# A change to a kernel

A Trainium2 kernel in raw Bass. Each change is traced through the code before it is run; then its result is given, and at the end why.

## The inputs

From the reference program:

~~~python
D_MODEL = 1024
BATCH = 1
SEQ = 512
DEPTH = 2
DEC_BATCH = 8
DEC_SEQ = 8
PAST_LEN = 256
PAGE_SIZE = 128
HEAD_DIM = 64
CONV_K = 4
RMS_EPS = 1e-6
MLP_HIDDEN = 4 * D_MODEL
QUERY_BLOCK = 128
N_AB = (DEPTH + 1) // 2
N_CD = DEPTH // 2
SSM_HEADS = D_MODEL // 64
SSM_HEAD_DIM = 64
SSM_INNER = SSM_HEADS * SSM_HEAD_DIM
SSM_GROUPS = 2
SSM_STATE = 128
SSM_CONV_DIM = SSM_INNER + 2 * SSM_GROUPS * SSM_STATE
SSM_CHUNK = 128
NSA_HEADS = D_MODEL // 64
NSA_KV_HEADS = 2
NSA_REP = NSA_HEADS // NSA_KV_HEADS
NSA_BLOCK = 64
NSA_TOPK = 16
NSA_WINDOW = 512
NSA_CMP_HIDDEN = 256
GDN_HEADS = D_MODEL // 128
GDN_HEAD_DIM = 128
GDN_WIDTH = GDN_HEADS * GDN_HEAD_DIM
GDN_CHUNK = 64
DIL_PATTERNS = ((128, 1), (512, 4), (2048, 16))
DIL_GROUPS = len(DIL_PATTERNS)
DIL_HEADS_PER_GROUP = 8
AB_IN = SSM_INNER + SSM_CONV_DIM + SSM_HEADS + NSA_HEADS * HEAD_DIM + 6 * NSA_KV_HEADS * HEAD_DIM + 3 * NSA_HEADS
AB_MIX = SSM_INNER + NSA_HEADS * HEAD_DIM
NEG = -1e30
~~~

The reference program's inputs, by name, type and shape:

~~~text
x_prompt: float32 [1, 512, 1024]
x_sample: float32 [8, 8, 1024]
cache_ssm_conv: float32 [1, 8, 3, 1536]
state_ssm: float32 [1, 8, 16, 64, 128]
cache_nsa_kv: float32 [1, 20, 128, 4, 2, 64]
cache_nsa_win_kv: float32 [1, 8, 256, 2, 2, 64]
cache_gdn_conv: float32 [1, 8, 3, 3072]
state_gdn: float32 [1, 8, 8, 128, 128]
cache_dil0_kv: float32 [1, 8, 128, 2, 8, 64]
cache_dil1_kv: float32 [1, 8, 256, 2, 8, 64]
cache_dil2_kv: float32 [1, 8, 256, 2, 8, 64]
page_table: int32 [8, 2]
norm_mix_pre: float32 [2, 1024]
norm_mix_post: float32 [2, 1024]
norm_mlp_pre: float32 [2, 1024]
norm_mlp_post: float32 [2, 1024]
mlp_w1: float32 [2, 1024, 4096]
mlp_w2: float32 [2, 4096, 1024]
ab_w_in: float32 [1, 1024, 4416]
ab_w_out: float32 [1, 2048, 1024]
ssm_conv_w: float32 [1, 4, 1536]
ssm_conv_b: float32 [1, 1536]
ssm_dt_bias: float32 [1, 16]
ssm_a_log: float32 [1, 16]
ssm_d: float32 [1, 16]
ssm_norm_w: float32 [1, 1024]
nsa_pe_k: float32 [1, 64, 64]
nsa_pe_v: float32 [1, 64, 64]
nsa_ck_w1: float32 [1, 4096, 256]
nsa_ck_w2: float32 [1, 256, 64]
nsa_cv_w1: float32 [1, 4096, 256]
nsa_cv_w2: float32 [1, 256, 64]
cd_w_in: float32 [1, 1024, 8720]
cd_w_out: float32 [1, 1536, 1024]
gdn_conv_w: float32 [1, 4, 3072]
gdn_dt_bias: float32 [1, 8]
gdn_a_log: float32 [1, 8]
gdn_norm_w: float32 [1, 128]
~~~

## The kernel

This version passes the check below. Parts that the changes do not touch are left out, as marked.

~~~python
from contextlib import ExitStack, contextmanager
import numpy as np
import concourse.bass as bass
from concourse import mybir
F32 = mybir.dt.float32
F32R = mybir.dt.float32r
I32 = mybir.dt.int32
ALU = mybir.AluOpType
ACT = mybir.ActivationFunctionType
AX = mybir.AxisListType
P = 128
D = 1024
KT = D // P
# ... lines 14 to 18 left out
TOK = SEQ + TS
HALF = TOK // 2
# ... lines 21 to 29 left out
SH = 16
SCONV = 1536
NH = 16
REP = 8
# ... lines 34 to 41 left out
SBLK = PAST // HD
# ... lines 43 to 57 left out
class Chain:
    def __init__(self, eng, sem):
        self.eng, self.sem, self.n = eng, sem, 0
# ... lines 61 to 94 left out
    K.at = {}
# ... lines 96 to 162 left out
    K.chunks = plan
    K.end, K.split_at, K.split_chunks = [], [], []
# ... lines 165 to 171 left out
    K.hi_sent = K.lo_sent = 0
    wide = set()
    for layer in range(2):
        wide |= set(range(K.at["mix", layer] + 6, K.at["mlp", layer] + 4 * MLP_ROUNDS))
    wide |= set(range(K.at["gz"], K.at["gz"] + 3))
    K.high_slot, K.high_free, held = [], [], {}
# ... lines 178 to 231 left out
    act.activation(ss, ss, ACT.Ln, scale=1.0 / n, bias=K.eps[0:ss.shape[0], :]).then_inc(link, 1)
    act.wait_ge(link, 1)
    return act.activation(ss, ss, ACT.Exp, scale=-0.5)
def half_of(b):
    return slice(b * HALF, (b + 1) * HALF)
# ... lines 237 to 360 left out
def wide_matmuls(K, pe, W, t, bank, half, ks=range(KT // 2)):
# ... lines 362 to 381 left out
def project(nc, K, name, units, masks=None, sync=None, early=(), ahead=0, wide_ahead=0):
# ... lines 383 to 455 left out
def initialise(nc, K):
    with ExitStack() as ctx:
        def tmp(name, shape, dt=I32):
            return ctx.enter_context(nc.sbuf_tensor(name, shape, dt))
# ... lines 460 to 468 left out
        with stage(nc, "iota_done", "dve_link", "x_zero") as (block, iota_done, dve_link, x_zero):
# ... lines 470 to 483 left out
            def _(pool):
                pool.memset(K.eps[:], EPS).then_inc(x_zero, 1)
                pool.memset(K.ones[:], 1.0).then_inc(x_zero, 1)
# ... lines 487 to 526 left out
class SampleMasks:
    def __init__(self, nc, ctx, rows, groups):
        self.rows, self.groups = rows, groups
        self.own, self.own2, self.own3 = (ctx.enter_context(nc.sbuf_tensor(f"i{rows}_own{i}", [P, 15, NS], I32)) for i in range(3))
        self.step = ctx.enter_context(nc.sbuf_tensor(f"i{rows}_row", [P, 1], I32))
        self.drawn, self.link = (ctx.enter_context(nc.semaphore(f"{n}{rows}")) for n in ("own_drawn", "own_link"))
# ... lines 533 to 560 left out
class LevelMasks:
    def __init__(self, nc, ctx):
        self.diff, self.xr, self.fi, self.pi, self.t1, self.t2, self.lo = (
            ctx.enter_context(nc.sbuf_tensor(f"l_{n}", [P, P], I32)) for n in ("diff", "xr", "fi", "pi", "t1", "t2", "lo"))
        self.drawn, self.link = (ctx.enter_context(nc.semaphore(n)) for n in ("level_drawn", "level_link"))
# ... lines 566 to 580 left out
class DilatedMasks:
    def __init__(self, nc, ctx):
        def tmp(name, shape):
            return ctx.enter_context(nc.sbuf_tensor(f"j_{name}", shape, I32))
        self.diff, self.t1, self.t2 = (tmp(n, [P, P]) for n in ("diff", "t1", "t2"))
        self.step, self.half = tmp("step", [P, 1]), tmp("half", [P, 1])
        self.key, self.kd, self.kd2 = (tmp(n, [P, PAST]) for n in ("key", "kd", "kd2"))
        self.hm = tmp("hm", [P, 2])
        self.sample = SampleMasks(nc, ctx, 1, ((0, 1), (1, 4), (2, 16)))
        self.drawn, self.link = (ctx.enter_context(nc.semaphore(n)) for n in ("dil_drawn", "dil_link"))
# ... lines 591 to 647 left out
def project_conv(nc, K, name, first, n_ch, HW, bias, SX, keep, work, state, qk=None, decays=None, ahead=0, levels=None):
# ... lines 649 to 654 left out
    before = K.end[first - 1] if first else 0
# ... lines 656 to 663 left out
    with stage(nc, f"{name}_raw", f"{name}_kept", f"{name}_tap", f"{name}_conv",
# ... lines 665 to 689 left out
        def _(pe):
# ... lines 691 to 695 left out
            for u in range(ahead // 2, n_ch + n_more):
# ... lines 697 to 702 left out
                if 0 <= u - 4 < n_sums:
# ... lines 704 to 708 left out
                    pe.matmul(K.PS[:, 7, 0:TS], K.ones[:], qk.RS[:, i, SEQ:TOK], start=True, stop=True).then_inc(summed, 1)
# ... lines 710 to 730 left out
        def roots(act, i0):
            logs_and_exps(act)
            for i in (i0, i0 + 2):
                x = qk.RS[:, i:i + 2, :]
                act.activation(x, x, ACT.Ln, scale=1.0, bias=K.eps[:]).then_inc(logged, 1)
            for i in (i0, i0 + 2):
                x = qk.RS[:, i:i + 2, :]
                act.wait_ge(logged, i // 2 + 1)
                act.activation(x, x, ACT.Exp, scale=-0.5).then_inc(rooted, 1)
        @block.scalar
        def _(act):
            if c:
                act.copy(in_halves(c.DTT[:, 0:TOK]), K.PS[0:SH, 6:8, 0:HALF]).then_inc(dt_out, 1)
            for u in range(n_ch):
# ... lines 745 to 752 left out
                act.copy(XC[:, u % 2, CONVK - 1:CONVK - 1 + HALF], K.PS[:, b, 0:HALF]).then_inc(raw_ready, 1)
                act.copy(XC[:, u % 2, CONVK - 1 + HALF:PW], K.PS[:, b + 1, 0:SEQ - HALF]).then_inc(raw_ready, 1)
                act.copy(s[:, :, CONVK - 1:], K.PS[:, b + 1, SEQ - HALF:HALF].rearrange("p (b s) -> p b s", b=NB)).then_inc(raw_ready, 1)
# ... lines 756 to 762 left out
                if 0 <= u - 1 < n_sums:
                    act.wait_ge(silu_done, u)
                    act.activation(qk.RS[:, u - 1, :], SX[:, u - 1, 0:TOK], ACT.Square).then_inc(squared, 1)
# ... lines 766 to 768 left out
                if c and u == 1:
                    act.wait_ge(exp_in, 1)
                    act.activation(c.sm[0][:], c.sm[0][:], ACT.Exp, scale=-1.0).then_inc(exp_out, 1)
# ... lines 772 to 855 left out
def units_ahead(K, pe, W, halves, pair=None):
# ... lines 857 to 877 left out
def ssm(nc, K, HW, rowp):
    NCH = SCONV // P
    with ExitStack() as ctx:
        def sb(name, shape):
            return ctx.enter_context(nc.sbuf_tensor(name, shape, F32))
# ... lines 883 to 903 left out
def ssd_tiles(nc, K, SX, Y, dt, la, dlast, acs, eacs, rowp, h0a):
    with ExitStack() as ctx:
        def sb(name, shape):
            return ctx.enter_context(nc.sbuf_tensor(name, shape, F32))
# ... lines 908 to 921 left out
        with ExitStack() as c2:
            UL = low[:, 0:1024].rearrange("p (s h n) -> p s h n", s=2, h=4)
            M = low[:, 1024:5120].rearrange("p (s h n) -> p s h n", s=2, h=SH)
            CB = c2.enter_context(nc.sbuf_tensor("d_CB", [P, 2, P], F32))
            ehl = c2.enter_context(nc.sbuf_tensor("d_ehl", [P, 2, SH], F32))
            with stage(nc, "tr_done", "x_copied", "ul_ready", "yd_ready", "tok_ready", "cb_done", "cb_masked", "r_done", "r_read",
# ... lines 928 to 1039 left out
                def _(act):
                    def rows(t):
# ... lines 1042 to 1045 left out
                        act.copy(xtok, K.PSF[:, 0:D]).then_inc(x_copied, 1)
                    def exps(t, hq):
# ... lines 1048 to 1050 left out
                        act.activation(m, m, ACT.Exp, scale=-1.0).then_inc(m_exp, 1)
                    def decay_masks(t):
                        for hq in range(4):
# ... lines 1054 to 1061 left out
                            act.activation(ehl[:, t % 2, 4 * hq:4 * hq + 4], R[:, :, P - 1], ACT.Exp).then_inc(r_read, 1)
# ... lines 1063 to 1071 left out
                def _(dve):
# ... lines 1073 to 1095 left out
                    def outputs(t):
# ... lines 1097 to 1100 left out
                        dve.tensor_tensor(Y[:, t, :], K.PSF[:, 2560:2560 + D], YD[:], ALU.add).then_inc(diag_read, 1)
# ... lines 1102 to 1106 left out
                    def state(t):
                        if t == 0:
                            dve.wait_ge(s_done, t + 1)
                            dve.tensor_copy(H[:], K.PSF[:, 1536:1536 + D]).then_inc(h_ready, 1)
                        else:
                            do(dve.tensor_tensor(heads(H[:]), heads(H[:]), bc(ehl[:, t % 2, :], 2, HD), ALU.mult))
                            dve.wait_ge(s_done, t + 1)
                            dve.tensor_tensor(H[:], H[:], K.PSF[:, 1536:1536 + D], ALU.add).then_inc(h_ready, 1)
# ... lines 1115 to 1135 left out
def ssd_sample(nc, K, Y, la, eacs, xdw, Btok, H, tmp, h0T, CTm, low, h0, request_state, chunk):
    HP = SH // 2
    GROUPS = 4
    with ExitStack() as ctx:
# ... lines 1140 to 1144 left out
        with stage(nc, "lax_ready", "bm_ready", "turned", "t_copied", "yoff_done", "cd_mm", "cd_ready", "s_mm", "s_read",
# ... lines 1146 to 1151 left out
            def _(act):
                for b in range(NB):
# ... lines 1154 to 1157 left out
                    if b == 0:
                        act.wait_ge(cd_mm, 1)
                        act.activation(cdv[:].rearrange("p q b -> p (q b)"), K.PS[:, 6, 0:HP * NB],
                                       ACT.Exp).then_inc(cd_ready, 1)
# ... lines 1162 to 1313 left out
def ssm_norm(nc, K, Y, chunk):
    with ExitStack() as ctx:
        SQ = ctx.enter_context(nc.sbuf_tensor("n_sq", [P, D], F32))
        ss = ctx.enter_context(nc.sbuf_tensor("n_ss", [P, TT], F32))
        nw = ctx.enter_context(nc.sbuf_tensor("n_w", [P, KT], F32))
        with stage(nc, "sq_done", "rs_link", "rs_done", "h_ready", "t_done", "yt_copied", "nw_in") as (
# ... lines 1320 to 1327 left out
            def _(act):
# ... lines 1329 to 1331 left out
                for t in range(TT):
                    if t:
                        act.wait_ge(sq_done, t)
                    act.activation(SQ[:], Y[:, t, :], ACT.Square, accum_out=ss[:, t:t + 1]).then_inc(sq_done, 1)
                inv_rms(act, K, ss[:], D, sq_done, TT, rs_link).then_inc(rs_done, 1)
                split_high(K, act, chunk + 1)
            @block.vector
            def _(dve):
                dve.wait_ge(rs_done, 1)
                dve.wait_ge(nw_in, 16)
                for t in range(TT + 1):
                    if t < TT:
                        dve.tensor_scalar(Y[:, t, :], Y[:, t, :], ss[:, t:t + 1], None, ALU.mult).then_inc(h_ready, 1)
# ... lines 1345 to 1368 left out
def nsa(nc, K):
    with ExitStack() as ctx:
        def sb(name, shape):
            return ctx.enter_context(nc.sbuf_tensor(name, shape, F32))
# ... lines 1373 to 1432 left out
        with ExitStack() as c2:
            pe_rows = c2.enter_context(nc.sbuf_tensor("a_pe", [32, 2, P], F32))
            w2 = c2.enter_context(nc.sbuf_tensor("a_w2", [P, 2, 2, HD], F32))
            rows = [c2.enter_context(nc.sbuf_tensor("a_rows", [P, 4096], F32)),
# ... lines 1437 to 1441 left out
def nsa_compress(nc, K, chunk, rows, pe_rows, w2, QT, KV, KTT, KCT, VC, VCZ, PCT, GT):
# ... lines 1443 to 1452 left out
    S = work[:, 1024:1536].rearrange("p (t h n) -> p t h n", t=NT, h=NH)
# ... lines 1454 to 1456 left out
    with stage(nc, "pe_turned", "k_turned", "k_copied", "turned", "t_copied", "hid_silu", "hid_turned", "hid_copied", "out_mm",
# ... lines 1458 to 1464 left out
        def _(act):
            def hidden(kv):
                act.wait_ge(K.mm, K.end[chunk + 4 * kv + 3])
# ... lines 1468 to 1472 left out
            act.activation(flat, flat, ACT.Exp, scale=SCALE).then_inc(exp_done, 1)
# ... lines 1474 to 1545 left out
        def _(dve):
# ... lines 1547 to 1572 left out
            for t in range(NT):
                ps = K.PS[:, 2, t * P:(t + 1) * P].rearrange("p (m g n) -> p g m n", m=REP, g=2)
# ... lines 1575 to 1603 left out
def nsa_prompt(nc, K, QT, KV, KTT, VCZ, PCT, GT, VC, GS):
    units = [(m, i, j) for m in range(REP) for i in range(NT) for j in range(2)]
    N = len(units)
    with ExitStack() as ctx:
        def sb(name, shape):
            return ctx.enter_context(nc.sbuf_tensor(name, shape, F32))
# ... lines 1610 to 1614 left out
        with stage(nc, "s_mm", "nm_ready", "exp_done", "r_ready", "p_even", "p_odd", "turned", "t_act", "t_dve", "pv_done",
# ... lines 1616 to 1697 left out
            def _(act):
# ... lines 1699 to 1704 left out
                for u in range(N):
# ... lines 1706 to 1711 left out
                    for g in range(2):
                        act.wait_ge(nm_ready, 2 * u + g + 1)
                        act.activation(E[:, u % 3, g, 0:L], E[:, u % 3, g, 0:L], ACT.Exp, scale=-1.0,
                                       bias=mx[:, u % 3, g:g + 1], accum_out=sm[:, u % 3, g:g + 1]).then_inc(exp_done, 1)
# ... lines 1716 to 1772 left out
def nsa_sample(nc, K, KV, KTT, KCT, GS):
# ... lines 1774 to 1777 left out
    with ExitStack() as ctx:
        def sb(name, shape):
            return ctx.enter_context(nc.sbuf_tensor(name, shape, F32))
# ... lines 1781 to 1790 left out
        with stage(nc, "k_turned", "k_copied", "c_mm", "c_ready", "c_exp", "s_mm", "nm_ready", "exp_done", "p_ready",
# ... lines 1792 to 1798 left out
            def _(pe):
# ... lines 1800 to 1812 left out
                def scores(b):
# ... lines 1814 to 1817 left out
                    for j, (new, old) in enumerate(((0, NS), (PAST, 0))):
                        bank = 2 + 2 * (b % 2) + j
                        pe.matmul(K.PS[:, bank, new:new + NS], request_queries(KV, b), KTT[:, j, t0:t0 + NS], start=True, stop=True)
                        pe.matmul(K.PS[:, bank, old:old + PAST], request_queries(KV, b), KTb[:, b % 2, j * PAST:(j + 1) * PAST],
# ... lines 1822 to 1856 left out
            def _(act):
# ... lines 1858 to 1863 left out
                for b in range(NB):
# ... lines 1865 to 1868 left out
                    for j in range(2):
                        act.wait_ge(nm_ready, 2 * b + j + 1)
                        act.activation(E[:, b % 4, cols[j]], E[:, b % 4, cols[j]], ACT.Exp, scale=-1.0, bias=mx[:, b, j:j + 1],
                                       accum_out=sm[:, b, j:j + 1]).then_inc(exp_done, 1)
                    if b == 0:
                        act.wait_ge(c_ready, 1)
                        act.activation(Pc[:], Pc[:], ACT.Exp, scale=SCALE).then_inc(c_exp, 1)
            @block.vector
            def _(dve):
# ... lines 1878 to 1886 left out
                def compressed_front():
                    dve.wait_ge(c_mm, 1)
                    ps = K.PS[:, 6, 256:256 + NB * SBLK].rearrange("p (b n) -> p b n", b=NB)
                    do(dve.tensor_reduce(mc[:], ps, AX.X, ALU.max))
                    dve.tensor_tensor(Pc[:], ps, bc(mc[:], 2, SBLK), ALU.subtract).then_inc(c_ready, 1)
# ... lines 1892 to 1918 left out
                for s in range(NB + 2):
# ... lines 1920 to 1925 left out
                    if s == 1:
                        compressed_back()
                    if 1 <= s <= NB:
                        back(s - 1)
# ... lines 1930 to 1937 stand in the diff
RS1, RS2 = (1, 3), (2, 4)
def chain_ones1(K, pe, C, b, need):
    pe.wait_ge(C.ss1, need)
    pe.matmul(K.PS[:, C.bank + b, 0:HALF], K.ones[:], K.SS1[:, b, :], start=True, stop=True).then_inc(C.ones, 1)
def chain_ones2(K, pe, C, b):
    pe.wait_ge(C.ss2, 7 * (b + 1))
    pe.matmul(K.PS[:, C.bank + b, 0:HALF], K.ones[:], K.SS2[:, b, :], start=True, stop=True).then_inc(C.ones, 1)
def chain_rms(K, act, C, b, n):
    rs = K.PS[:, C.bank + b, 0:HALF]
    act.wait_ge(C.ones, n)
    act.activation(rs, rs, ACT.Ln, scale=1.0 / D, bias=K.eps[:]).then_inc(C.link, 1)
# ... lines 1949 to 1971 stand in the diff
        act.wait_ge(C.x_new, i + 1)
        if i >= 4:
            j, kk = (i - 4) // KT, (i - 4) % KT
            act.wait_ge(C.ss2, 7 * j + max(kk, 1))
        act.activation(K.SQ2[:, i % 4, :], K.XT[:, k, half_of(b)], ACT.Square).then_inc(C.sq2, 1)
def chain_add(K, pool, C, b, ks=range(1, KT)):
# ... lines 1978 to 1985 left out
def chain_h(K, dve, C, b):
    x = half_of(b)
    dve.wait_ge(C.rs, RS2[b])
    dve.wait_ge(C.x_new, KT * (b + 1))
    for k in range(KT):
        dve.scalar_tensor_tensor(K.HT[:, k, x], K.XT[:, k, x], K.normT[:, C.pre, k:k + 1], K.PS[:, C.bank + b, 0:HALF],
                                 ALU.mult, ALU.mult).then_inc(C.h, 1)
def chain_high(K, act, C, b):
    x = half_of(b)
    for k in range(KT):
        act.wait_ge(C.h, KT * b + k + 1)
        act.copy(K.HH[:, k, x], K.HT[:, k, x]).then_inc(C.hh, 1)
def chain_low(K, pool, C, b):
    x = half_of(b)
    for k in range(KT):
        pool.wait_ge(C.hh, KT * b + k + 1)
        pool.tensor_tensor(K.HTr[:, k, x], K.HT[:, k, x], K.HH[:, k, x].bitcast(F32), ALU.subtract).then_inc(C.hl, 1)
def half_product(K, pe, out, wh, wl, c, b, C=None):
    x = half_of(b)
    n = 0
    for k in range(KT):
        if C is not None:
# ... lines 2008 to 2012 left out
def first_pair(K, pe, outs, wh, wl, C):
    x = half_of(0)
# ... lines 2015 to 2026 left out
def layer_tail(nc, K, layer, parts):
    NC, NA = len(parts), sum(parts)
    mix, up0 = K.at["mix", layer], K.at["mlp", layer]
    order = mlp_order()
    LAST = MLP_ROUNDS - 1
    before = K.end[mix - 1]
    pieces = [(o, None) for o in range(6)] + [(o, b) for b in range(2) for o in (6, 7)]
# ... lines 2034 to 2039 left out
    final_mm = K.end[up0 + 2 * order.index((False, LAST - 1))]
    def up_at(r, j):
        first = K.end[up0 + 2 * order.index((True, r)) - 1]
        return first + (4 + j if r == 0 else j) + 1
    def down_at(r, o):
        return K.end[up0 + 2 * order.index((False, r)) - 1] + o + 1
    with ExitStack() as ctx:
        def sb(name, shape, dt=F32):
            return ctx.enter_context(nc.sbuf_tensor(f"lt{layer}_{name}", shape, dt))
        def high_low(name, shape):
            at = -(-nc.sbuf_base // 32) * 32
# ... lines 2051 to 2061 stand in the diff
        def whole(r, j):
            return K.YT[:, 8 * (r % 2) + j + 4, 0:TOK]
        with stage(nc, "a_high", "a_low", "x_back", "relu_done", "sq_done", "high_done", "low_done", "acc_done", "z_out",
                   "turned", "y_act", "y_dve") as (
                block, a_high, a_low, x_back, relu_done, sq_done, high_done, low_done, acc_done, z_out,
# ... lines 2067 to 2073 stand in the diff
                if layer:
                    sp.dma_start(K.XT[:, :, 0:TOK], K.x_mid).then_inc(x_back, 16)
                fill_ring(K, sp, up0 + 2 * len(order) - 1 + RING)
                if layer == 0:
                    sp.wait_ge(Z.x_new, 2 * KT)
                    sp.dma_start(K.x_mid, K.XT[:, :, 0:TOK]).then_inc(K.x_in, 16)
# ... lines 2080 to 2088 left out
            def _(pe):
                def mix_product(o, b, c, W, first):
                    k0, kt = sum(parts[:c]), parts[c]
                    wh, wl = W
                    col, x = slice((o % 2) * P, (o % 2 + 1) * P), half_of(b)
                    for k in range(kt):
# ... lines 2095 to 2097 left out
                        for m, (w, y) in enumerate(((wh, AH), (wh, K.YTr), (wl, AH))):
                            last = pe.matmul(K.PS[:, 2 * (o % 3) + b, 0:HALF], w[:, k, col], y[:, k0 + k, x],
                                             start=(c == 0 and k == 0 and m == 0),
                                             stop=(c == NC - 1 and k == kt - 1 and m == 2), skip_group_check=True)
                    return last
                for q in range(3):
                    for c in range(NC):
# ... lines 2105 to 2111 stand in the diff
                                last.then_inc(K.mm, 1)
                        if c < NC - 1:
                            last.then_inc(K.mm, 1)
                for b in range(2):
                    for c in range(NC):
# ... lines 2117 to 2123 stand in the diff
                            if b == 1 and o == 6 and c == 0:
                                chain_ones1(K, pe, A, 0, 8)
                chain_ones2(K, pe, A, 0)
                chain_ones1(K, pe, A, 1, 10)
                first_pair(K, pe, [K.PS[:, j, 0:HALF] for j in range(2)], *split_wait(K, pe, up0), A)
                for j, b in up_halves[2:]:
# ... lines 2130 to 2132 left out
                    half_product(K, pe, K.PS[:, j, 0:HALF], wh, wl, slice((j % 2) * P, (j % 2 + 1) * P), b,
# ... lines 2134 to 2136 left out
                def up(r):
                    for half in range(2):
                        wh, wl = split_wait(K, pe, up0 + 2 * order.index((True, r)) + half)
                        for j in range(2):
# ... lines 2141 to 2143 left out
                            for b in range(2):
                                last = half_product(K, pe, K.PS[:, 2 * (u % 2) + b, 0:HALF], wh, wl, c, b)
# ... lines 2146 to 2150 left out
                def down(r):
                    pe.wait_ge(high_done, 4 * (r + 1))
                    pe.wait_ge(low_done, 4 * (r + 1))
                    for half in range(1 if r == LAST - 1 else 2):
                        wh, wl = split_wait(K, pe, up0 + 2 * order.index((False, r)) + half)
                        for o in range(4 * half, 4 * half + 4):
# ... lines 2157 to 2159 left out
                            for b in range(2):
                                last = down_product(r, o, half_of(b), K.PS[:, 4 + 2 * (v % 2) + b, 0:HALF], wh, wl)
# ... lines 2162 to 2166 left out
                for i, (r, o, b) in enumerate(final):
# ... lines 2168 to 2174 left out
                    down_product(r, o, half_of(b), K.PS[:, 4 + i % 4, 0:HALF], *Ws[n]).then_inc(K.mm, 1)
                    if (r, o, b) == (LAST - 1, KT // 2, 1):
                        chain_ones1(K, pe, Z, 0, KT)
                if layer == 0:
                    chain_ones2(K, pe, Z, 0)
                    chain_ones1(K, pe, Z, 1, 2 * KT)
                    pe.wait_ge(acc_done, final_acc + 22)
                    first_pair(K, pe, [K.PS[:, z_banks[i], 0:HALF] for i in range(2)], *split_wait(K, pe, gz), Z)
                    for i, (j, b) in enumerate(z_halves):
                        if i < 2:
# ... lines 2185 to 2192 stand in the diff
                        if (j, b) == (3, 0):
                            chain_ones2(K, pe, Z, 1)
# ... lines 2195 to 2201 stand in the diff
                        last.then_inc(K.mm, 1)
                else:
                    chain_ones1(K, pe, Z, 1, 2 * KT)
                    for t, n in TILES:
                        pe.wait_ge(Z.x_new, KT if t < 2 else 2 * KT)
# ... lines 2207 to 2209 left out
                        for k in range(KT):
                            o = 2048 + (t % 2) * D + k * P
                            last = pe.transpose(K.PSF[0:n, o:o + P], K.XT[:, k, t * P:t * P + n], K.ident[:])
                        last.then_inc(turned, 1)
            @block.scalar
            def _(act):
# ... lines 2216 to 2218 left out
                    split_high(K, act, mix + c)
                    for k in range(k0, k0 + kt):
                        act.copy(AH[:, k, :], K.YT[:, k, 0:TOK]).then_inc(a_high, 1)
                    k0 += kt
# ... lines 2223 to 2238 stand in the diff
                    else:
                        split_high(K, act, mix + (e // 2 + 1) * NC + NC - 1)
                    piece(e)
                split_high(K, act, up0)
                piece(6)
                piece(7)
                chain_rms(K, act, A, 0, 1)
# ... lines 2246 to 2253 left out
                def relu_half(j, b):
                    act.wait_ge(K.mm, K.end[up0 - 1] + 4 * b + j + 1)
                    act.activation(whole(0, j)[:, half_of(b)], K.PS[:, j, 0:HALF], ACT.Relu).then_inc(relu_done, 1)
                relu_half(0, 0)
                relu_half(1, 0)
                chain_rms(K, act, A, 1, 4)
# ... lines 2260 to 2280 left out
                                act.wait_ge(K.mm, down_at(r - 2, KT - 1))
                            act.activation(in_halves(whole(r, j)), both_halves(K, u % 2), ACT.Relu).then_inc(relu_done, 1)
                            if j % 2 == 0:
                                ahead(2 * i + half + 2)
# ... lines 2285 to 2293 stand in the diff
                if layer == 0:
                    chain_square(K, act, Z, 0, (0, 1))
                    for i in range(KT):
                        square_acc(KT + i)
                        if i + 2 < KT:
                            chain_square(K, act, Z, 0, (i + 2,))
# ... lines 2300 to 2302 left out
                    chain_rms_both(K, act, Z)
                    chain_high(K, act, Z, 0)
                    split_high(K, act, gz + 2)
                    chain_square(K, act, Z, 1, range(8))
                    chain_rms(K, act, Z, 1, 4)
                    chain_high(K, act, Z, 1)
                    for i, (j, b) in enumerate(z_halves):
                        act.wait_ge(K.mm, z_first + i + 1)
                        act.activation(K.YT[:, j, half_of(b)], K.PS[:, z_banks[i], 0:HALF], ACT.Silu).then_inc(z_out, 1)
# ... lines 2312 to 2314 left out
                    for j in (6, 7):
                        act.wait_ge(K.mm, z_first + j + 7)
                        b = 4 + 2 * (j % 2)
                        act.activation(in_halves(K.YT[:, j, 0:TOK]), K.PS[:, b:b + 2, 0:HALF], ACT.Silu).then_inc(z_out, 1)
                else:
                    for i in range(KT):
                        square_acc(KT + i)
                    chain_rms(K, act, Z, 1, 2)
                    for t, n in TILES:
                        act.wait_ge(turned, t + 1)
                        o = 2048 + (t % 2) * D
                        act.copy(YO[0:n, t, 0:512], K.PSF[0:n, o:o + 512]).then_inc(y_act, 1)
            @block.gpsimd
            def _(pool):
# ... lines 2329 to 2334 left out
                if layer == 0:
                    split_low(K, pool, gz - 1)
                    chain_add(K, pool, Z, 0)
                    split_low(K, pool, gz + 1)
                    chain_low(K, pool, Z, 0)
                    split_low(K, pool, gz + 2)
                    chain_low(K, pool, Z, 1)
                    split_low(K, pool, gz + 4)
                    pool.wait_ge(Z.hl, 2 * KT)
# ... lines 2344 to 2347 left out
            def _(dve):
                for k in range(NA):
                    dve.wait_ge(a_high, k + 1)
                    dve.tensor_tensor(K.YTr[:, k, 0:TOK], K.YT[:, k, 0:TOK], AH[:, k, :].bitcast(F32), ALU.subtract).then_inc(a_low, 1)
# ... lines 2352 to 2366 stand in the diff
                    dve.wait_ge(x_back, 16)
                chain_x(K, dve, A, 0, (0, 1))
                chain_x(K, dve, A, 0, (2, 3))
                sum_piece(8)
# ... lines 2371 to 2377 left out
                for i, (up, r) in enumerate(order):
# ... lines 2379 to 2388 left out
                    elif r < LAST:
                        for o in range(KT // 2 if r == LAST - 1 else KT):
# ... lines 2391 to 2393 left out
                            acc, ps = in_halves(ACC[:, o, :]), K.PS[:, b:b + 2, 0:HALF]
                            if r == 0:
                                dve.tensor_copy(acc, ps).then_inc(acc_done, 1)
                            else:
                                dve.wait_ge(acc_done, v + 1 - KT)
                                dve.tensor_tensor(acc, acc, ps, ALU.add).then_inc(acc_done, 1)
                def add_final(i):
                    r, o, b = final[i]
                    acc = ACC[:, o, half_of(b)]
                    dve.wait_ge(K.mm, final_mm + i + 1)
                    if r == LAST and o >= KT // 2:
                        dve.wait_ge(acc_done, final_acc + final.index((LAST - 1, o, b)) + 1)
                    else:
                        dve.wait_ge(acc_done, KT * r - KT + o + 1)
                    dve.tensor_tensor(acc, acc, K.PS[:, 4 + i % 4, 0:HALF], ALU.add).then_inc(acc_done, 1)
# ... lines 2409 to 2415 stand in the diff
                        dve.wait_ge(Z.ss1, i)
                        dve.tensor_tensor(K.SS1[:, b, :], K.SS1[:, b, :], sq, ALU.add).then_inc(Z.ss1, 1)
                for i, (r, o, b) in enumerate(final):
                    add_final(i)
# ... lines 2420 to 2422 left out
                    elif (o, b) == (KT // 2, 1):
                        sum_last(KT - 1)
                    if KT + 6 <= i < 2 * KT + 6:
                        chain_x(K, dve, Z, 0, (i - KT - 6,))
# ... lines 2427 to 2438 stand in the diff
                        dve.wait_ge(turned, t + 1)
                        o = 2048 + (t % 2) * D + 512
                        dve.tensor_copy(YO[0:n, t, 512:D], K.PSF[0:n, o:o + 512]).then_inc(y_dve, 1)
def gdn_cols(p):
    return [(i * 512, i * GW + p * 512, 512) for i in range(3)]
def gdn(nc, K):
    with ExitStack() as ctx:
        def sb(name, shape):
            return ctx.enter_context(nc.sbuf_tensor(name, shape, F32))
        C = Ctx()
        C.beta, C.gcum, C.dl, C.beg, C.g = (sb(f"g_{n}", [P, TT, GH]) for n in ("beta", "gc", "dl", "beg", "g"))
        C.nw = sb("g_nw", [P, 1])
# ... lines 2451 to 2454 left out
        K.QE = nc.alloc_sbuf_tensor_at("g_QE", [P, 2, 2, TOK], F32, offset=Q_HOME)
# ... lines 2456 to 2476 left out
def gdn_scalars(nc, K, chunk, C, HW):
    U = TT * GH
    with ExitStack() as ctx:
        def sb(name, shape):
            return ctx.enter_context(nc.sbuf_tensor(name, shape, F32))
# ... lines 2482 to 2489 left out
        with stage(nc, "rows_in", "conv_in", "conv_turned", "padded", "ba_out", "ba_turned", "exp_in", "exp_out", "g_ready", "cum_mm",
# ... lines 2491 to 2503 left out
            def _(act):
# ... lines 2505 to 2509 left out
                act.wait_ge(K.mm, K.end[chunk])
                act.copy(in_halves(BAT[:, 0:TOK]), K.PS[0:2 * GH, 4:6, 0:HALF]).then_inc(ba_out, 1)
# ... lines 2512 to 2515 left out
                act.activation(rowp[:, 0, :], rowp[:, 0, :], ACT.Exp).then_inc(exp_out, 1)
                act.wait_ge(exp_in, 1)
                act.activation(sm[0][:], sm[0][:], ACT.Exp, scale=-1.0).then_inc(exp_out, 1)
                split_high(K, act, chunk + 2)
                act.wait_ge(cum_out, 1)
                act.activation(dlf, dlf, ACT.Exp).then_inc(exp_out, 1)
                act.activation(eg[:], gcf, ACT.Exp).then_inc(exp_out, 1)
            @block.tensor
            def _(pe):
# ... lines 2525 to 2538 left out
                for t in range(TT):
                    pe.matmul(cum[:, t * GH:(t + 1) * GH], K.U5[:, t, :], C.g[:, t, :], start=True, stop=True)
                    last = pe.matmul(total[:, t * GH:(t + 1) * GH], K.ones[:] if t < NT else K.B8[:], C.g[:, t, :],
# ... lines 2542 to 2566 left out
def gdn_norm(nc, K, C, SX, high, N, h0, chunk):
# ... lines 2568 to 2570 left out
    with stage(nc, "squared", "summed", "logged", "rs_ready", "gated", "used") as (
# ... lines 2572 to 2580 left out
        def _(pe):
            W = split_wait(K, pe, chunk)
            units_ahead(K, pe, W, ((0, 0),))
            for i in range(N):
                pe.wait_ge(squared, i + 1)
                pe.matmul(K.PS[:, 4 + i, :], K.ones[:], RS[:, i, 0:SEQ], start=True, stop=True)
                pe.matmul(K.PS[:, 3, i * TS:(i + 1) * TS], K.ones[:], RS[:, i, SEQ:TOK], start=True, stop=True).then_inc(summed, 1)
            units_ahead(K, pe, W, ((0, 1), (1, 0)))
        @block.scalar
        def _(act):
            logs_and_exps(act)
            for i in range(N):
                act.activation(RS[:, i, :], tiles[i], ACT.Square).then_inc(squared, 1)
            act.wait_ge(summed, N)
            act.activation(RS[:, :, 0:SEQ], K.PS[:, 4:4 + N, :], ACT.Ln, scale=1.0 / P, bias=K.eps[:])
            act.activation(RS[:, :, SEQ:TOK], K.PS[:, 3, 0:N * TS].rearrange("p (s n) -> p s n", s=N), ACT.Ln,
                           scale=1.0 / P, bias=K.eps[:]).then_inc(logged, 1)
            act.wait_ge(logged, 1)
            for i in range(N):
                act.activation(RS[:, i, :], RS[:, i, :], ACT.Exp, scale=-0.5).then_inc(rs_ready, 1)
# ... lines 2601 to 2611 left out
def gdn_pair(nc, K, C, SX, bigs, S, pair, h_base, chunk):
# ... lines 2613 to 2624 left out
        b.S = S[:, heads[a], :]
# ... lines 2626 to 2630 left out
        b.bank = 4 * a
        b.A = K.PSF[:, 2048 * a:2048 * a + TP]
# ... lines 2633 to 2649 left out
    PE, AC, DV, PO = at
    with stage(nc, "pe_0", "pe_1", "act_0", "act_1", "dve_0", "dve_1", "pool_0", "pool_1", "s0_in", "dve_link") as (
# ... lines 2652 to 2694 left out
        def _(act):
            if pair == 0:
                act.preload_act_table(ACT.Exp)
            for a, b in enumerate(B):
                act.wait_ge(dves[a], DV["DT"])
                act.activation(b.E, b.A, ACT.Exp).then_inc(acts[a], 1)
                act.activation(b.DT, b.DT, ACT.Exp).then_inc(acts[a], 1)
# ... lines 2702 to 2730 left out
            for a, b in enumerate(B):
                f = K.PSF[:, 2048 * a + o:2048 * a + o + 512]
                act.wait_ge(pes[a], PE["svt"])
                act.copy(b.VN4, K.PS[0:TS, b.bank + 1, 0:P]).then_inc(acts[a], 1)
# ... lines 2735 to 2741 left out
        def _(dve):
# ... lines 2743 to 2788 left out
            for a, b in enumerate(B):
                dve.wait_ge(pes[a], PE["ss"])
# ... lines 2791 to 2793 left out
        def _(pe):
# ... lines 2795 to 2805 left out
            for a, b in enumerate(B):
                wide(a, b.A, K.ones[:], b.UG).then_inc(pes[a], 1)
                wide(a, b.Bp, K.ones[:], b.IB).then_inc(pes[a], 1)
# ... lines 2809 to 2873 left out
            for a, b in enumerate(B):
                pe.wait_ge(acts[a], AC["VT"])
                pe.wait_ge(dves[a], DV[("S", NT - 1)])
                pe.transpose(K.PS[0:TS, b.bank + 1, 0:P], b.TM[:, SEQ:TOK], K.ident[:]).then_inc(pes[a], 1)
# ... lines 2878 to 2889 left out
def dilated(nc, K):
    HP = DH // 2
    with ExitStack() as ctx:
        def sb(name, shape):
            return ctx.enter_context(nc.sbuf_tensor(name, shape, F32))
        K.MS = sb("MS", [P, OLD])
        K.HM = sb("HM", [P, 2])
# ... lines 2897 to 2924 left out
def dilated_keys(nc, K, chunk, KD, KS):
# ... lines 2926 to 2932 left out
    with stage(nc, "k_rows", "k_sums", "turned", "k_copied") as (block, k_rows, k_sums, turned, k_copied):
# ... lines 2934 to 2988 left out
        def _(act):
            for i, (g, t) in enumerate(units):
# ... lines 2991 to 2995 left out
                act.wait_ge(K.mm, K.end[chunk + 2 * g] + i % TT + 1)
# ... lines 2997 to 2999 left out
        def _(dve):
            def sums(i):
                g, t = units[i]
                dve.wait_ge(K.mm, K.end[chunk + 2 * g] + 1)
# ... lines 3004 to 3013 left out
def dilated_prompt_heads(nc, K, q_tiles, KD, V, spare):
# ... lines 3015 to 3022 left out
    with ExitStack() as ctx:
        nm = ctx.enter_context(nc.sbuf_tensor("f_nm", [P, 3, 2], F32))
        sm = ctx.enter_context(nc.sbuf_tensor("f_sm", [P, 3, 2], F32))
# ... lines 3026 to 3164 left out
def dilated_sample(nc, K, q_tiles, KD, V, spare):
# ... lines 3166 to 3174 left out
    with ExitStack() as ctx:
        mx = ctx.enter_context(nc.sbuf_tensor("v_mx", [P, 2], F32))
        sm = ctx.enter_context(nc.sbuf_tensor("v_sm", [P, 2], F32))
# ... lines 3178 to 3342 left out
def build(nc, K, upto=99):
    SPENT.clear()
    with ExitStack() as ctx:
        def sb(name, shape, dt=F32):
            return ctx.enter_context(nc.sbuf_tensor(name, shape, dt))
        def sem(name):
            return ctx.enter_context(nc.semaphore(name))
        K.n_phys = K.nsa_kv.shape[1]
        K.PS = ctx.enter_context(nc.psum_tensor("PS", [P, 8, 512], F32))
        K.PSF = K.PS[:].rearrange("p b n -> p (b n)")
# ... lines 3353 to 3355 left out
        K.X = sb("X", [P, KT * TP])
        K.XT = K.X[:].rearrange("p (k n) -> p k n", k=KT)
        K.HF, K.HH = sb2("HH", [P, KT, TP])
        K.HT, K.HTr = sb2("HT", [P, KT, TP])
        K.YT, K.YTr = sb2("YT", [P, 16, TP])
        K.WR, K.WRr = sb2("WR", [P, RING, KT * CW])
        K.WH = sb("WH", [P, HIGHS, KT * CW], F32R)
        K.eps = sb("eps", [P, 1])
        K.normT = sb("normT", [P, 8, KT])
        K.ident, K.ones, K.B8, K.CM = (sb(n, [P, P]) for n in ("ident", "ones", "B8", "CM"))
        UN = sb("UN", [P, 2 * TT * P])
        K.U5, K.NM5 = (UN[:, i * TT * P:(i + 1) * TT * P].rearrange("p (t n) -> p t n", t=TT) for i in range(2))
        K.MJ = UN[:]
        K.CV, K.CN = sb("CV", [P, NT, NBLK]), sb("CN", [P, NT, NBLK])
        K.R8, K.SELH = sb("R8", [8, P]), sb("SELH", [P, NH])
        K.SELC, K.SELT = sb("SELC", [P, NB, TS]), sb("SELT", [P, NB])
        K.MO = sb("MO", [P, 3, 15, NS])
        K.w_landed = [sem(f"w_landed{i}") for i in range(RING)]
        K.x_in, K.small_in, K.past_in, K.kept, K.state_out, K.weights_in = (
            sem(n) for n in ("x_in", "small_in", "past_in", "kept", "state_out", "weights_in"))
        K.n_weights_in = 0
        K.mm, K.hi, K.lo, K.upper_out = (sem(n) for n in ("mm", "hi", "lo", "upper_out"))
        K.n_upper_out = 0
        K.keys_out = [sem(f"keys_out{i}") for i in range(4)]
        K.request_in = sem("request_in")
        K.h0_in = [sem(f"h0_in{i}") for i in range(2)]
        K.rows_in, K.mlp_in, K.gates_in = sem("rows_in"), sem("nsa_mlp_in"), sem("gates_in")
        K.old_keys, K.old_values = ([sem(f"old_{n}{i}") for i in range(3)] for n in ("keys", "values"))
        K.n_state_out, K.n_keys_out = 0, [0] * 4
        K.issued = 0
        plan_chunks(K)
        K.x_mid = nc.dram_tensor("x_mid", (P, KT, TOK), F32).ap()
        K.table = sb("table", [1, NB * PAGES], I32)
        K.table_in = sem("table_in")
        YTF = K.YT[:].rearrange("p k n -> p (k n)")
        K.conv_rows, K.norm_rows = YTF[:, KT * TP:KT * TP + SCONV], YTF[0:8 * KT, KT * TP + SCONV:KT * TP + SCONV + P]
# ... lines 3392 to 3442 left out
    K = Ctx()
# ... lines 3444 to 3447 left out
     K.gdn_dt_bias, K.gdn_a_log, K.gdn_norm_w) = (i[n] for n in _INS)
    K.dil = (d0, d1, d2)
# ... lines 3450 to 3452 left out
    K.o_dil_p, K.o_dil_s = (p0, p1, p2), (s0, s1, s2)
    K.past = nc.dram_tensor("past_rows", (NB, PAST, 4 * 2 * HD), F32).ap()
    K.gate_rows = nc.dram_tensor("gate_rows", (TS, 3 * NH), F32).ap()
# ... lines 3456 to 3458 left out
~~~

## The check

Each version is built for the chip and then run in the instruction-level simulator with its race detector on. The run must end, and the outputs must be finite and agree with the reference within bounds. A version can fail by a data race, a semaphore race, a deadlock, NaN or inf, wrong values, a read of memory that it has not written, or a refusal by the build. The simulator fills memory that was never written with NaN and refuses most reads of bytes that still belong to an earlier tile.

## Change 1, to the kernel above

~~~diff
--- before.py
+++ after.py
@@ -1930,8 +1930,8 @@
                     if s >= 2:
                         y(s - 2)
 class Norms:
-    def __init__(self, nc, ctx, name, M, post, pre, bank):
-        self.M, self.post, self.pre, self.bank = M, post, pre, bank
+    def __init__(self, nc, ctx, name, M, post, pre, bank, scratch):
+        self.M, self.post, self.pre, self.bank, self.scratch = M, post, pre, bank, scratch
         (self.sq1, self.ss1, self.ones, self.link, self.rs, self.scaled, self.x_new, self.sq2, self.ss2, self.h,
          self.hh, self.hl) = (ctx.enter_context(nc.semaphore(f"{name}_{s}")) for s in (
              "sq1", "ss1", "ones", "link", "rs", "scaled", "x_new", "sq2", "ss2", "h", "hh", "hl"))
@@ -1949,23 +1949,21 @@
     act.wait_ge(C.link, n)
     act.activation(rs, rs, ACT.Exp, scale=-0.5).then_inc(C.rs, 1)
 def chain_rms_both(K, act, C):
-    rs = [K.PS[:, C.bank + b, 0:HALF] for b in range(2)]
-    for b in range(2):
-        act.wait_ge(C.ones, 2 + b)
-        act.activation(rs[b], rs[b], ACT.Ln, scale=1.0 / D, bias=K.eps[:]).then_inc(C.link, 1)
-    act.wait_ge(C.link, 3)
-    for b in range(2):
-        act.activation(rs[b], rs[b], ACT.Exp, scale=-0.5).then_inc(C.rs, 1)
+    chain_rms(K, act, C, 0, 2)
+    chain_rms(K, act, C, 1, 3)
 def chain_x(K, dve, C, b, ks, n=None):
     x = half_of(b)
     dve.wait_ge(C.rs, RS1[b] if n is None else n)
+    def scaled(k):
+        return K.PS[:, C.scratch[b][k % len(C.scratch[b])], 0:HALF]
     for k in ks:
-        m = C.M[:, k, x]
-        dve.scalar_tensor_tensor(m, m, K.normT[:, C.post, k:k + 1], K.PS[:, C.bank + b, 0:HALF], ALU.mult,
-                                 ALU.mult).then_inc(C.scaled, 1)
+        if KT * b + k >= len(C.scratch[b]):
+            dve.wait_ge(C.x_new, KT * b + k + 1 - len(C.scratch[b]))
+        dve.scalar_tensor_tensor(scaled(k), C.M[:, k, x], K.normT[:, C.post, k:k + 1], K.PS[:, C.bank + b, 0:HALF],
+                                 ALU.mult, ALU.mult).then_inc(C.scaled, 1)
     for k in ks:
         dve.wait_ge(C.scaled, KT * b + k + 1)
-        dve.tensor_tensor(K.XT[:, k, x], K.XT[:, k, x], C.M[:, k, x], ALU.add).then_inc(C.x_new, 1)
+        dve.tensor_tensor(K.XT[:, k, x], K.XT[:, k, x], scaled(k), ALU.add).then_inc(C.x_new, 1)
 def chain_square(K, act, C, b, ks):
     for k in ks:
         i = KT * b + k
@@ -2051,11 +2049,13 @@
             return sb(name, shape, F32R), nc.alloc_sbuf_tensor_at(f"lt{layer}_{name}f", shape, F32, offset=at)
         K.WX = sb("WX", [P, 2, KT * CW], F32R)
         AH, ACC = high_low("AH", [P, NA, TOK])
-        SQ1 = sb("SQ1", [P, 2, 2, HALF])
         K.SS1, K.SS2 = sb("SS1", [P, 2, HALF]), sb("SS2", [P, 2, HALF])
         K.SQ2 = sb("SQ2", [P, 4, HALF])
-        A = Norms(nc, ctx, f"mid{layer}", K.HT, 4 + 2 * layer, 2 * layer + 1, 6)
-        Z = Norms(nc, ctx, f"end{layer}", ACC, 5 + 2 * layer, 2, 0)
+        A = Norms(nc, ctx, f"mid{layer}", K.HT, 4 + 2 * layer, 2 * layer + 1, 6, ((4, 5), (4, 5)))
+        Z = Norms(nc, ctx, f"end{layer}", ACC, 5 + 2 * layer, 2, 0, ((1,), (2, 3)))
+        def piece_banks(e):
+            o, b = pieces[e]
+            return K.PS[:, 2 * (o % 3):2 * (o % 3) + 2, 0:HALF] if b is None else K.PS[:, 2 * (o % 3) + b, 0:HALF]
         def hidden(r, j):
             o = 8 * (r % 2) + j
             return K.YTr[:, o, 0:TOK], K.YTr[:, o + 4, 0:TOK]
@@ -2067,7 +2067,7 @@
                 turned, y_act, y_dve):
             gz = K.at["gz"]
             z_first = K.end[gz - 1]
-            z_banks = (4, 5, 6, 7, 2, 3) * 2
+            z_banks = (4, 5, 6, 7) * 3
             YO = K.HT[:].rearrange("p k n -> p (k n)").rearrange("p (t d) -> p t d", t=TT)
             @block.sync
             def _(sp):
@@ -2105,7 +2105,7 @@
                         W = split_wait(K, pe, mix + q * NC + c)
                         for o in (2 * q, 2 * q + 1):
                             if c == 0 and o >= 3:
-                                pe.wait_ge(A.sq1, o - 2)
+                                pe.wait_ge(A.ss1, o - 2)
                             for b in range(2):
                                 last = mix_product(o, b, c, W, o == 0)
                             if c == NC - 1:
@@ -2117,7 +2117,7 @@
                         W = split_wait(K, pe, mix + 3 * NC + c)
                         for o in (6, 7):
                             if c == 0:
-                                pe.wait_ge(A.sq1, o - 2)
+                                pe.wait_ge(A.ss1, o - 2)
                             last = mix_product(o, b, c, W, False)
                             if c == NC - 1 or (b == 1 and o == 7):
                                 last.then_inc(K.mm, 1)
@@ -2185,8 +2185,8 @@
                             continue
                         if i < 4:
                             pe.wait_ge(acc_done, final_acc + 21 + i)
-                        elif i >= 6:
-                            pe.wait_ge(z_out, i - 5)
+                        else:
+                            pe.wait_ge(z_out, i - 3)
                         wh, wl = split_wait(K, pe, gz + j // 2)
                         half_product(K, pe, K.PS[:, z_banks[i], 0:HALF], wh, wl, slice((j % 2) * P, (j % 2 + 1) * P), b,
                                      Z if j == 0 else None).then_inc(K.mm, 1)
@@ -2195,7 +2195,7 @@
                     for j in (6, 7):
                         if j == 6:
                             wh, wl = split_wait(K, pe, gz + 3)
-                        pe.wait_ge(z_out, 2 * j - 4)
+                        pe.wait_ge(z_out, 2 * j - 2)
                         for b in range(2):
                             last = half_product(K, pe, K.PS[:, 4 + 2 * (j % 2) + b, 0:HALF], wh, wl,
                                                 slice((j % 2) * P, (j % 2 + 1) * P), b)
@@ -2223,16 +2223,12 @@
                 def piece(e):
                     o, b = pieces[e]
                     act.wait_ge(K.mm, mo_at[e])
-                    if e >= 2:
-                        act.wait_ge(A.ss1, e - 1)
+                    ps = piece_banks(e)
                     if b is None:
-                        ps = K.PS[:, 2 * (o % 3):2 * (o % 3) + 2, 0:HALF]
                         act.copy(in_halves(K.HT[:, o, 0:TOK]), ps)
-                        act.activation(SQ1[:, e % 2], ps, ACT.Square).then_inc(A.sq1, 1)
                     else:
-                        ps = K.PS[:, 2 * (o % 3) + b, 0:HALF]
                         act.copy(K.HT[:, o, half_of(b)], ps)
-                        act.activation(SQ1[:, e % 2, b, :], ps, ACT.Square).then_inc(A.sq1, 1)
+                    act.activation(ps, ps, ACT.Square).then_inc(A.sq1, 1)
                 for e in range(6):
                     if e % 2 == 0:
                         split_high(K, act, mix + (e // 2 + 1) * NC)
@@ -2285,9 +2281,9 @@
                 def square_acc(i):
                     o, b = i % KT, i // KT
                     act.wait_ge(acc_done, final_acc + final.index((LAST, o, b)) + 1)
-                    if i >= 4:
-                        act.wait_ge(Z.ss1, i - 3)
-                    act.activation(SQ1[:, (i % 4) // 2, i % 2, :], ACC[:, o, half_of(b)], ACT.Square).then_inc(Z.sq1, 1)
+                    if i >= 2:
+                        act.wait_ge(Z.ss1, i - 1)
+                    act.activation(K.PS[:, 2 + i % 2, 0:HALF], ACC[:, o, half_of(b)], ACT.Square).then_inc(Z.sq1, 1)
                 for i in range(KT):
                     square_acc(i)
                 chain_rms(K, act, Z, 0, 1)
@@ -2352,15 +2348,12 @@
                 def sum_piece(e):
                     o, b = pieces[e]
                     dve.wait_ge(A.sq1, e + 1)
-                    if b is None:
-                        if o == 0:
-                            dve.tensor_copy(K.SS1[:], SQ1[:, 0]).then_inc(A.ss1, 1)
-                        else:
-                            dve.wait_ge(A.ss1, e)
-                            dve.tensor_tensor(K.SS1[:], K.SS1[:], SQ1[:, e % 2], ALU.add).then_inc(A.ss1, 1)
+                    ss = K.SS1[:] if b is None else K.SS1[:, b, :]
+                    if o == 0:
+                        dve.tensor_copy(ss, piece_banks(e)).then_inc(A.ss1, 1)
                     else:
                         dve.wait_ge(A.ss1, e)
-                        dve.tensor_tensor(K.SS1[:, b, :], K.SS1[:, b, :], SQ1[:, e % 2, b, :], ALU.add).then_inc(A.ss1, 1)
+                        dve.tensor_tensor(ss, ss, piece_banks(e), ALU.add).then_inc(A.ss1, 1)
                 for e in range(8):
                     sum_piece(e)
                 if layer:
@@ -2409,7 +2402,7 @@
                 def sum_last(i):
                     o, b = i % KT, i // KT
                     dve.wait_ge(Z.sq1, i + 1)
-                    sq = SQ1[:, (i % 4) // 2, i % 2, :]
+                    sq = K.PS[:, 2 + i % 2, 0:HALF]
                     if o == 0:
                         dve.tensor_copy(K.SS1[:, b, :], sq).then_inc(Z.ss1, 1)
                     else:
@@ -2427,12 +2420,14 @@
                 sum_last(2 * KT - 1)
                 if layer == 0:
                     chain_h(K, dve, Z, 0)
+                    dve.wait_ge(Z.ss1, 2 * KT)
                     for k in range(0, KT, 2):
                         chain_x(K, dve, Z, 1, (k, k + 1))
                         chain_add(K, dve, Z, 1, range(max(k - 2, 1), k))
                     chain_add(K, dve, Z, 1, (6, 7))
                     chain_h(K, dve, Z, 1)
                 else:
+                    dve.wait_ge(Z.ss1, 2 * KT)
                     for k in range(0, KT, 2):
                         chain_x(K, dve, Z, 1, (k, k + 1), 2)
                     for t, n in TILES:
~~~

### Trace

1. The hunks, in order.
- `Norms` gains `scratch`.
- `chain_rms_both` becomes two `chain_rms` calls, (0,2) then (1,3).
- `chain_x` writes its scaled product to PSUM banks `C.scratch[b]`, no longer in place to `C.M`, with a new wait on `C.x_new`.
- `SQ1` goes. A gets scratch (4,5) for both halves, Z gets (1,) and (2,3). `piece_banks` is new.
- `z_banks` becomes (4,5,6,7)*3.
- The PE mix waits move from `A.sq1` to `A.ss1`. The z waits become `z_out >= i-3` and `2*j-2`.
- `piece` squares in place and loses its `A.ss1` wait.
- `square_acc` and `sum_last` use banks 2+i%2.
- `sum_piece` reads the piece's banks. Two waits `Z.ss1 >= 2*KT` are added on DVE.

2. `chain_rms_both`. The shown tail of `chain_rms` is `wait link n`, then Exp with `rs`. For n=1, 2, 3, 4, `link` and `rs` both reach 1, 2, 3, 4. `RS1=(1,3)` and `RS2=(2,4)` match. Now rs=2 can arrive before ones=3. Does the early release expose bank 7 (or Z's bank 1)? `chain_h` for b=0 reads only bank 6 (or 0), so it does not. In layer 1, Z uses n=1 and 2, and `chain_x(..., 2)` waits for rs 2.

3. Mix pieces. HALF=(512+64)/2=288 fp32, 1152 bytes, inside one 2 KiB bank. Piece 0 has banks 0-1, piece 1 has 2-3, piece 2 has 4-5, piece 3 has 0-1 again. PE for o=3 waits ss1>=1, which `sum_piece(0)` gives after reading banks 0-1. o=4 waits 2, o=5 waits 3, o=6 waits 4 (piece 3, banks 0-1), o=7 waits 5 (piece 4, banks 2-3). Pieces 6..9 sit in banks 0, 2, 1, 3. The b=1 products write banks 1 and 3 while ACT squares 0 and 2, so there is no shared bank.

4. Does the `A.ss1` wait removed from `piece` leave something open? It protected SQ1 slot e%2. The squares now live in the piece's own bank, and for pieces 0 to 4 its next writer is PE, closed by the ss1 waits of step 3. The up products follow: `first_pair` writes banks 0 and 1 after `chain_ones1(K, pe, A, 1, 10)`, so ss1>=10 and all ten pieces have been read. Banks 2 and 3 come later on PE.

5. In-place square: `act.copy(HT, ps)`, then `act.activation(ps, ps, Square)`. Can the second write overtake the copy's read? ACT is strict FIFO by the Trainium skill's tensor-engine page, and both stream the same addresses in order with the copy ahead, so likely not, though nothing waits between the two. This is write-after-read, not the stale read-after-write that the VectorE page warns of. Each output element is formed from its own input. fp32 ACT writes to PSUM are legal, and the sq1 increment is on the square itself. DVE reads only after sq1.

6. `sum_piece` shapes: for b None, SS1 is [P,2,288] and `piece_banks` is [P,2,288]. For e>=6 both are [P,288]. o==0 occurs only at e=0. The chained wait ss1>=e remains. PE now depends on DVE, whose sums depend on ACT's sq1 and the `a_low` work; no printed wait of those sums is on a later PE product.

7. `chain_x` for A. k=0,1 write banks 4,5. Their last reader was `sum_piece(5)`, and `sum_piece(6)` waited ss1>=6. k=2 waits x_new>=1, k=3 waits 2. At b=1, k=0 waits 8+0+1-2=7 and k=1 waits 8. The last pair waits 13 and 14. A pair per call needs only adds of the previous call. The A b=1 calls are in left-out lines 2371 to 2377; a call of three or more ks would stall there, and that cannot be seen. PE's next writer of banks 4-5 is `down(0)`, behind high_done/low_done, hence behind the b=1 relus, whose products need HT of b=1 and thus `chain_h`'s x_new>=16.

8. Operands: `scalar_tensor_tensor` takes M from SBUF, rs from PSUM and a pointer scalar. The add takes XT from SBUF and one PSUM tensor. Each has a single PSUM tensor input and fp32 output, which is legal.

9. Z, b=0, scratch bank 1. One k per call: k=0 has no wait, k=1 waits x_new>=1, k=7 waits 7. The last call is at i=21. Earlier users of bank 1 are up products read by relus on ACT, and rs>=1 comes after all of those. Next writer: `chain_ones1(Z, 1, 16)`. Its ss1=16 comes from `sum_last(15)`, later on DVE than the k=7 add, and that queue is strict FIFO. In layer 0, `chain_ones2(Z,0)` also needs squares made after x_new 8.

10. `square_acc` and `sum_last`. Squaring i=2 waits ss1>=1, squaring i=15 waits ss1>=14, each the sum that read the same bank. Could the shallower ring cycle with `chain_square`? `sum_last(8+m)` needs square 8+m, behind `chain_square` of k=m+1, needing x_new>=m+2. The printed count puts that `chain_x` at i=15+m. If, as its b=0 counterpart suggests, `sum_last(8+m)` stands near i=17+m, it is later. The sum positions at 2420 to 2422 are left out; square 8+m additionally needs sum 6+m, earlier in sequence.

11. Z, b=1, banks 2,3: the new wait ss1>=16 covers DVE's reads, and sq1=16 the ACT writes. k=0 waits x_new>=7, k=2 waits 9, k=7 waits 14. Pairs again. Layer 1's transposes start at column 2048, banks 4-7.

12. z halves. i=0,1 use banks 4,5 after final_acc+22, which covers final products 20 and 21. i=2 and 3 wait for +23 and +24. i=4 waits z_out>=1 (bank 4 from i=0), and i=11 waits 8. j=6 waits 10 (i=8,9 held banks 4,5), and j=7 waits 12 (banks 6,7).

13. Deadlock question: z_out starts only after ACT's `chain_rms(Z,1,4)`, which needs `chain_ones2(Z,1)`, issued by PE after (3,0). PE now stops at i=4 where it stopped at i=6, so (3,0) must have index at most 3. `z_halves` is left out. `first_pair` with `half_of(0)` fixes (0,0) and (1,0) first. No b=1 half can precede (3,0), since b=1 needs that same ones product. Ascending j then puts (3,0) at 3, so ones2 is issued before the i=4 wait. After that, ACT's first silu itself waits only for mm z_first+1, behind `chain_high` for b=1. The split calls at 2312 to 2314 are unseen.

14. Weighing. Every printed bank handover has a matching count, PSUM operands are legal, and SBUF use shrinks. The riskiest new access is the z ring of four banks with its tighter wait; the `(j, b) == (3, 0)` call before i=4 closes it under ascending order. For memory, bank 1 as Z scratch is closed by `chain_ones1(K, pe, Z, 1, 2 * KT)`. The version is expected to pass, with the remaining doubt on a deadlock through left-out lines.

Verdict before the run: it passes the check (chance of passing: 84 in 100).

### Result

The version passed the check.

## Why change 1 passed

A near version failed with a data race:

~~~text
PsumBankConflict: PSUM bank conflict (core 0): PE WRITE(PS) and the earlier Activation READ(PS) both use PSUM bank 5, partitions 0-31, and nothing orders them: the earlier instruction is Activation instruction #734 and engine PE is only synchronized with Activation instructions through #733.
Prior Instruction I-12964 : ACT Activation wait:S[mm]>=205 out=[dt.float32@YT_set+2208:[[10240, 128], [1, 288]]] in=[dt.float32@PS_set+2560:[[4096, 128], [1, 288]], 0, 1, 0] func=ActivationFunctionType.Silu  update:S[z_out_7756]++1
[cut]
~~~

From that version to this one:

~~~diff
--- before.py
+++ after.py
@@ -2196,5 +2196,5 @@
                         if j == 6:
                             wh, wl = split_wait(K, pe, gz + 3)
-                        pe.wait_ge(z_out, 2 * j - 4)
+                        pe.wait_ge(z_out, 2 * j - 2)
                         for b in range(2):
                             last = half_product(K, pe, K.PS[:, 4 + 2 * (j % 2) + b, 0:HALF], wh, wl,
~~~

Twelve z halves now cycle over four banks: with `z_banks = (4, 5, 6, 7) * 3`, indices 8 and 9 sit in banks 4 and 5, and 10 and 11 in 6 and 7. The products for j=6 and j=7 write banks 4-5 and 6-7. They therefore need `z_out` at 10 and 12, which `pe.wait_ge(z_out, 2 * j - 2)` gives.

The near version keeps `2 * j - 4`, which is 8 and 10. Under the old `(4, 5, 6, 7, 2, 3) * 2` those values sufficed: the last readers of banks 4-5 were indices 6 and 7, and of banks 6-7 indices 8 and 9.

In the message the Silu reads `PS_set+2560`, and 2560/512 is bank 5. It writes `YT_set+2208`, which is 3*640+288, so j=3, b=1. Bank 5 is shared by indices 1, 5 and 9; a wait of 8 leaves only index 9 open. The PE write is likely the j=6, b=1 product, since the message does not name it. Bank 4 was not reported, likely because `split_wait(K, pe, gz + 3)` follows a later ACT instruction; those ACT lines are left out.

The deciding rule is in the code (each bank's last reader must be counted) and in the PSUM page: two engines on one bank and quadrant at once collide.

On a chip. No chip run of this version is shown, and a pass in the simulator leaves that open.

The trace in hindsight. The forecast was right. Step 12 decided it: "j=6 waits 10 (i=8,9 held banks 4,5), and j=7 waits 12" is exactly what the near version lacks. Three steps leaned on left-out lines. Step 13 assumed the order of `z_halves`; the message, with (3,1) in bank 5 and so at index 9, fits (3,0) at index 3, and the pass shows no stall at the `i - 3` wait. Step 10 guessed where the b=1 sums stand, and step 7 could not see the A calls for b=1; the pass shows that neither stalls in the simulator. Step 14 ranked the z ring riskiest, though it pointed to the ordering around (3,0) more than to the j=6 wait.

To carry over. When a change shortens a ring of PSUM banks, recompute for every later writer, including those outside the ring's loop, which index last read its bank, and compare that count with the writer's wait.
